# Transformer layer: three-branch attention, gated spatial mixing and convolutional gated feed-forward

A Trainium2 kernel in Tile, and a series of changes to it. Each change is traced through the code, then its result is given.

The kernel streams weight chunks through three `wraw` slots on the `nc.sync` queue, splits each into a high and a low `F32R` part in three `whi` and three `wlo` slots, and forms every projection from three TensorE matmuls per product. After the first, which uses `misc` banks, projection panels accumulate over the feature dimension in four PSUM banks tagged `pb0` to `pb3`, while short-lived results use four `misc` banks. Work that follows a panel, such as head norms, transposes and compression, is queued by `later` and written into the code of the next panel by `tick`. Attention runs over 16 units of one head group and one query block, with filler matmuls of the output projection between the steps, and the feed-forward network follows in four chunks. Semaphores and slot waits are generated from the tile accesses, so data dependencies and slot releases order the engines.

## The inputs

The reference program's inputs, by name, type and shape:

~~~text
x: float32 [1, 512, 2048]
attn_norm_w: float32 [2048]
w_in: float32 [2048, 4656]
q_norm_w: float32 [64]
k_norm_w: float32 [3, 64]
cmp_pos: float32 [2, 32, 64]
cmp_w1: float32 [2, 2048, 256]
cmp_w2: float32 [2, 256, 64]
gmlp_ln_w: float32 [1024]
gmlp_ln_b: float32 [1024]
spatial_w: float32 [8, 128, 128]
spatial_b: float32 [8, 128]
w_out: float32 [2048, 2048]
ffn_norm_w: float32 [2048]
w_up: float32 [2048, 11264]
conv_w: float32 [3, 11264]
conv_b: float32 [11264]
w_down: float32 [5632, 2048]
~~~

## The kernel

This version passes the check below.

~~~python
from contextlib import ExitStack
import numpy as np
import concourse.bass as bass
import concourse.tile as tile
from concourse import mybir
from concourse.masks import make_identity
from concourse._compat import with_exitstack
F32 = mybir.dt.float32
F32R = mybir.dt.float32r
I32 = mybir.dt.int32
AF = mybir.ActivationFunctionType
ALU = mybir.AluOpType
PSUM = bass.MemoryType.PSUM
DRAM = bass.MemoryType.DRAM
P = 128
T = 512
D = 2048
KT = D // P
NH, NG, R, DH = 16, 4, 4, 64
NCMP, CS, CB = 31, 16, 32
FF = 5632
FT = FF // P
NEG = -1e34
FLOOR = -1e31
SLOPES = np.power(2.0, -8.0 * np.arange(1, NH + 1) / NH).astype(np.float32)
S1, S2, S3 = 368, 320, 384
FILL = (1, 4, 2, 1)
CHUNKS = (12, 12, 10, 10)
@with_exitstack
def layer(ctx: ExitStack, tc: tile.TileContext, xT, xtok, anw, fnw, w_kc, w_zv, w_zu, w_s1, w_s2, w_s3,
          w_q, cw1, cw2, cpos, qnw, knw, lnw, lnb, spw, spb, woa, wob, wu, wd, cv, dtab, ctab, out):
    nc = tc.nc
    V, A, G, TE = nc.vector, nc.scalar, nc.gpsimd, nc.tensor
    def pool(name, bufs=1, side=None, **kw):
        return tc.tile_pool(name=name, bufs=bufs, side=side, reuse_waits="tile", **kw)
    const = ctx.enter_context(pool("const"))
    ctx_b = ExitStack()
    ctx_g = ExitStack()
    acst = ctx_b.enter_context(pool("acst", side="right"))
    ident = const.tile([P, P], F32, name="ident")
    make_identity(nc, ident)
    ones = const.tile([P, 1], F32, name="ones")
    V.memset(ones, 1.0)
    anw_s = acst.tile([P, KT], F32, name="anw_s")
    G.dma_start(anw_s, anw)
    warm = const.tile([P, 1], F32, name="warm")
    A.activation(warm, ones, AF.Gelu_apprx_tanh)
    fnw_s = const.tile([P, KT], F32, name="fnw_s")
    G.dma_start(fnw_s, fnw)
    cv_s = const.tile([P, 2 * FT, 4], F32, name="cv_s")
    G.dma_start(cv_s, cv)
    qnw_s = acst.tile([P, NH, DH], F32, name="qnw_s")
    G.dma_start(qnw_s[:, 0], qnw.to_broadcast([P, DH]))
    for h in range(NH - 1, -1, -1):
        G.tensor_scalar(qnw_s[:, h], qnw_s[:, 0], float(np.float32(DH ** -0.5 / float(SLOPES[h]))), None, op0=ALU.mult)
    dist = acst.tile([P, T], F32, name="dist")
    G.dma_start(dist, dtab)
    cdist = acst.tile([P, 4, 32], F32, name="cdist")
    G.dma_start(cdist, ctab)
    knw_s = acst.tile([P, 3, DH], F32, name="knw_s")
    for i in range(3):
        G.dma_start(knw_s[:, i], knw[i:i + 1].to_broadcast([P, DH]))
    cpos_s = acst.tile([P, 2, 16], F32, name="cpos_s")
    G.dma_start(cpos_s, cpos)
    gates = acst.tile([P, 4, 48], F32, name="gates")
    rstd = const.tile([P, 4], F32, name="rstd")
    rrow = const.tile([P, T], F32, name="rrow")
    small = ctx.enter_context(pool("small", 2))
    def rsqrt(dst, x):
        n = x.free_size() if hasattr(x, "free_size") else x.shape[-1]
        t = small.tile([P, 32], F32, tag="nt", name="nt")[:, :n]
        ti = small.tile([P, 32], I32, tag="nti", name="nti")[:, :n]
        y = small.tile([P, 32], F32, tag="ny", name="ny")[:, :n]
        V.tensor_scalar(ti, x.bitcast(I32), 1, None, op0=ALU.logical_shift_right)
        V.tensor_scalar(y.bitcast(I32), ti, -1.0, float(0x5F3759DF), op0=ALU.mult, op1=ALU.add)
        for i in range(3):
            V.tensor_tensor(t, x, y, op=ALU.mult)
            V.tensor_tensor(t, t, y, op=ALU.mult)
            V.tensor_scalar(t, t, -0.5, 1.5, op0=ALU.mult, op1=ALU.add)
            V.tensor_tensor(y if i < 2 else dst, y, t, op=ALU.mult)
    def mean_rsqrt(dst, ss, n, eps):
        m = small.tile([P, 32], F32, tag="nm", name="nm")[:, :ss.shape[-1]]
        V.tensor_scalar(m, ss, 1.0 / n, eps, op0=ALU.mult, op1=ALU.add)
        rsqrt(dst, m)
    wraw = ctx.enter_context(pool("wraw", 3))
    wsp = ctx.enter_context(pool("wsp", 3))
    chunks = []
    for j in range(8):
        chunks.append((w_kc[j], 1024))
    for p, n in ((0, 6), (1, 2)):
        for j in range(n):
            chunks.append((w_zv[p, j], 1024))
        for j in range(4):
            chunks.append((cw1[p, j], 1024))
        for j in range(n, 8):
            chunks.append((w_zv[p, j], 1024))
    for p in range(2):
        for j in range(8):
            chunks.append((w_zu[p, j], 1024))
    for p in range(2):
        for j in range(8):
            chunks.append((w_q[p, j], 1024))
    for w, n in ((w_s1, S1), (w_s2, S2), (w_s3, S3)):
        for j in range(8):
            chunks.append((w[j], 2 * n))
    for f in range(16):
        chunks.append((wob[f], 1024))
    for p in range(4):
        for j in range(4):
            chunks.append((woa[p, j], 1024))
    f0 = 0
    for c in CHUNKS:
        for p in range(f0 // 2, (f0 + c) // 2):
            for j in range(8):
                chunks.append((wu[p, j], 1024))
        for p in range(4):
            for j in range(f0 // 2, (f0 + c) // 2):
                chunks.append((wd[p, j], 1024))
        f0 += c
    raws, splits = [], []
    st = {"i": 0}
    def load_next(parts=1):
        if len(raws) < len(chunks):
            ap, n = chunks[len(raws)]
            t = wraw.tile([P, 1024], F32, tag="wraw", name="wraw")[:, :n]
            for i in range(parts):
                s = slice(n * i // parts, n * (i + 1) // parts)
                nc.sync.dma_start(t[:, s], ap[:, s])
            raws.append((t, n))
    def split_part(t, n, hi, lo, j, parts, eng):
        s = slice(n * j // parts, n * (j + 1) // parts)
        A.copy(hi[:, s], t[:, s])
        eng.tensor_tensor(lo[:, s], t[:, s], hi[:, s].bitcast(F32), op=ALU.subtract)
    def split_next(parts=0):
        i = len(splits)
        if i < len(chunks):
            while len(raws) < min(i + 2, len(chunks)):
                load_next()
            t, n = raws[i]
            hi = wsp.tile([P, 1024], F32R, tag="whi", name="whi")[:, :n]
            lo = wsp.tile([P, 1024], F32R, tag="wlo", name="wlo")[:, :n]
            if not parts:
                parts = 2 if i == 0 else 1
                for j in range(parts):
                    split_part(t, n, hi, lo, j, parts, V)
            splits.append((hi, lo))
            return t, n, hi, lo
    def next_w():
        i = st["i"]
        st["i"] += 1
        while len(splits) < min(i + 2, len(chunks)):
            split_next()
        return splits[i]
    pend = []
    def later(n, fn, *a):
        pend.append([n, fn, a])
    def tick():
        for e in list(pend):
            e[0] -= 1
            if e[0] <= 0:
                pend.remove(e)
                e[1](*e[2])
    def mm3(o, ah, al, bh, bl, start, stop):
        TE.matmul(o, ah, bh, start=start, stop=False)
        TE.matmul(o, ah, bl, start=False, stop=False)
        TE.matmul(o, al, bh, start=False, stop=stop)
    def panel_fm(banks, hs, nk, hook=None):
        for j in range(nk // 2):
            hi, lo = next_w()
            for c in range(4):
                for k in range(2):
                    kt = 2 * j + k
                    w = slice(k * 512 + c * 128, k * 512 + c * 128 + 128)
                    mm3(banks[c], hi[:, w], lo[:, w], hs[kt][0], hs[kt][1], kt == 0, kt == nk - 1)
            if hook:
                hook(j)
            tick()
    def panel_tm(banks, hs, n, hook=None):
        for j in range(8):
            hi, lo = next_w()
            for t in range(4):
                s = slice(t * 128, t * 128 + 128)
                for k in range(2):
                    kt = 2 * j + k
                    w = slice(k * n, k * n + n)
                    o = banks[t][:, :n]
                    TE.matmul(o, hs[kt][0][:, s], hi[:, w], start=kt == 0, stop=False)
                    TE.matmul(o, hs[kt][0][:, s], lo[:, w], start=False, stop=False)
                    TE.matmul(o, hs[kt][1][:, s], hi[:, w], start=False, stop=kt == 15)
            if hook:
                hook(j)
            tick()
    def split(dh, dl, x, eng=None):
        A.copy(dh, x)
        (eng or V).tensor_tensor(dl, x, dh.bitcast(F32), op=ALU.subtract)
    KC = [acst.tile([P, P], F32R, name=f"kc{i}") for i in range(2)]
    VC = acst.tile([32, NG, P], F32R, name="vc")
    dram = ctx.enter_context(pool("dram", space=DRAM))
    QD = [dram.tile([P, R, T], F32R, name=f"qd{g}") for g in range(NG)]
    KD = [dram.tile([P, NG, 4, 2, P], F32R, name=f"kd{i}") for i in range(2)]
    VD = [dram.tile([P, 1024], F32R, name=f"vd{g}") for g in range(NG)]
    AD = [dram.tile([P, 4, 4, P], F32R, name=f"ad{g}") for g in range(NG)]
    with pool("h") as hp, \
            pool("pan", space=PSUM) as pan, \
            pool("mis", 4, space=PSUM) as mis:
        def newpanel():
            return [pan.tile([P, T], F32, tag=f"pb{i}", name=f"pb{i}") for i in range(4)]
        def row_bcast():
            b = pan.tile([P, T], F32, tag="pb3", name="rowb")
            for t in range(4):
                TE.transpose(b[:, t * 128:(t + 1) * 128], rstd[:, t:t + 1].to_broadcast([P, P]), ident)
            A.copy(rrow, b)
        H = []
        for k in range(KT):
            H.append((hp.tile([P, T], F32R, name=f"hh{k}"), hp.tile([P, T], F32R, name=f"hl{k}")))
        gm = ExitStack()
        gm1 = gm.enter_context(pool("gm1"))
        v_s = gm1.tile([P, 4, 1024], F32, name="v_s")
        vsum = gm1.tile([P, 2, 4], F32, name="vsum")
        with pool("cmp") as cp, pool("xin", 3) as xin:
            banks = [mis.tile([P, T], F32, tag="misc", name=f"kv{i}") for i in range(4)]
            ssq = cp.tile([P, 4, 2], F32, name="ssq")
            def load_x(j):
                x2 = xin.tile([P, 2, T], F32, tag="x2", name="x2")
                for k in range(2):
                    nc.sync.dma_start(x2[:, k], xT[j, :, k * T:(k + 1) * T])
                    if j == 0 and k == 0:
                        load_next(2)
                if j == 0:
                    load_next()
                for k in range(2):
                    kt = 2 * j + k
                    A.activation(H[kt][0], x2[:, k], AF.Copy, scale=anw_s[:, kt:kt + 1])
                    V.scalar_tensor_tensor(H[kt][1], x2[:, k], anw_s[:, kt:kt + 1], H[kt][0].bitcast(F32),
                                           op0=ALU.mult, op1=ALU.subtract)
            def sumsq(i):
                t, hf = divmod(i, 2)
                xt = xin.tile([P, 1024], F32, tag="xt", name="xt", bufs=2)
                G.dma_start(xt, xtok[t * 128:(t + 1) * 128, hf * 1024:(hf + 1) * 1024])
                A.activation(xt, xt, AF.Square, accum_out=ssq[:, t, hf:hf + 1])
            load_x(0)
            load_x(1)
            def hook(j):
                if j + 2 < 8:
                    load_x(j + 2)
                sumsq(j)
            panel_fm(banks, H, KT, hook)
            BLK = [None, None]
            z = cp.tile([P, 16 * NG], F32, name="z")
            V.memset(z, 0.0)
            def blocks(v, banks):
                bh = cp.tile([P, 16, NG, 32], F32R, tag="bh", name="bh", bufs=2)
                bl = cp.tile([P, 16, NG, 32], F32R, tag="bl", name="bl", bufs=2)
                for b in (bh, bl):
                    V.tensor_copy(b[:, :, :, 31], z.rearrange("p (a b) -> p a b", a=16))
                for f in range(2):
                    raw = cp.tile([P, T], F32, tag="raw", name="raw", bufs=2)
                    V.tensor_tensor(raw, banks[2 * v + f], rrow, op=ALU.mult)
                    for gp in range(2):
                        g = 2 * f + gp
                        rg = cp.tile([P, T], F32, tag="rg", name="rg", bufs=2)
                        src = raw[gp * 64:(gp + 1) * 64]
                        A.copy(rg[0:64], src)
                        A.copy(rg[64:128, :T - 1], src[:, 1:])
                        rv = rg.rearrange("p (n l s) -> p l n s", l=CS // 2, s=2)
                        bt = cp.tile([P, 2, 8, 31], F32, tag="bt", name="bt")
                        for i in range(2):
                            V.tensor_tensor(bt[:, i], rv[:, :, i:i + NCMP, 0],
                                            cpos_s[:, v, 8 * i:8 * i + 8].rearrange("p (l o) -> p l o", o=1)
                                            .to_broadcast([P, 8, NCMP]), op=ALU.add)
                        bt = bt.rearrange("p i l n -> p (i l) n")
                        A.copy(bh[:, :, g, :31], bt)
                        V.tensor_tensor(bl[:, :, g, :31], bt, bh[:, :, g, :31].bitcast(F32), op=ALU.subtract)
                BLK[v] = bh, bl
            def stat():
                s4 = small.tile([P, 4], F32, name="s4")
                V.tensor_tensor(s4, ssq[:, :, 0], ssq[:, :, 1], op=ALU.add)
                mean_rsqrt(rstd, s4, D, 1e-6)
            stat()
            row_bcast()
            for v in range(2):
                later(1 + v, blocks, v, banks)
            def compress(v):
                bh, bl = BLK[v]
                o = mis.tile([P, T], F32, tag="misc", name="co")[:, :256]
                for j in range(4):
                    hi, lo = next_w()
                    for k in range(4):
                        l2 = 4 * j + k
                        w = slice(k * 256, k * 256 + 256)
                        ah = bh[:, l2].rearrange("p g n -> p (g n)")
                        al = bl[:, l2].rearrange("p g n -> p (g n)")
                        TE.matmul(o, ah, hi[:, w], start=l2 == 0, stop=False)
                        TE.matmul(o, ah, lo[:, w], start=False, stop=False)
                        TE.matmul(o, al, hi[:, w], start=False, stop=l2 == 15)
                ge = cp.tile([P, 256], F32, tag="ge", name="ge", bufs=2)
                A.activation(ge, o, AF.Gelu_apprx_tanh)
                w2 = cp.tile([P, 2, DH], F32, tag="w2", name="w2")
                G.dma_start(w2, cw2[v].rearrange("p (k d) -> p k d", k=2))
                w2h = cp.tile([P, 2, DH], F32R, tag="w2h", name="w2h", bufs=2)
                w2l = cp.tile([P, 2, DH], F32R, tag="w2l", name="w2l", bufs=2)
                split(w2h, w2l, w2)
                later(1, compress2, v, ge, w2h, w2l)
            def compress2(v, ge, w2h, w2l):
                tb = mis.tile([P, T], F32, tag="misc", name="ct")
                for k in range(2):
                    TE.transpose(tb[:, k * 128:(k + 1) * 128], ge[:, k * 128:(k + 1) * 128], ident)
                gh = cp.tile([P, 256], F32R, tag="gh", name="gh")
                gl = cp.tile([P, 256], F32R, tag="gl", name="gl")
                split(gh, gl, tb[:, :256])
                later(1, compress3, v, gh, gl, w2h, w2l)
            def compress3(v, gh, gl, w2h, w2l):
                o2 = mis.tile([P, T], F32, tag="misc", name="co2")[:, :DH]
                for k in range(2):
                    s = slice(k * 128, k * 128 + 128)
                    TE.matmul(o2, gh[:, s], w2h[:, k], start=k == 0, stop=False)
                    TE.matmul(o2, gh[:, s], w2l[:, k], start=False, stop=False)
                    TE.matmul(o2, gl[:, s], w2h[:, k], start=False, stop=k == 1)
                if v == 0:
                    cs = small.tile([P, 1], F32, name="cs")
                    sq = cp.tile([P, DH], F32, tag="sq", name="sq")
                    A.activation(sq, o2, AF.Square, accum_out=cs)
                    cr = small.tile([P, 1], F32, name="cr")
                    mean_rsqrt(cr, cs, DH, 1e-6)
                    kd = cp.tile([P, 2, DH], F32, tag="kd", name="kd")
                    for i in range(2):
                        V.scalar_tensor_tensor(kd[:, i], o2, cr, knw_s[:, 0], op0=ALU.mult, op1=ALU.mult)
                    later(1, compress4, kd)
                else:
                    vt = cp.tile([P, P], F32R, tag="vt", name="vt")
                    split(vt[:, :DH], vt[:, DH:], o2)
                    for g in range(NG):
                        A.copy(VC[:, g], vt[g * 32:(g + 1) * 32].bitcast(F32))
            def compress4(kd):
                tk = mis.tile([P, T], F32, tag="misc", name="ctk")[:, :P]
                TE.transpose(tk, kd.rearrange("p a d -> p (a d)"), ident)
                split(KC[0], KC[1], tk)
            for p in range(2):
                banks = newpanel()
                panel_tm(banks, H, 512, lambda j: compress(p) if j == (5, 1)[p] else None)
                for t in range(4):
                    A.activation(v_s[:, t, p * 512:(p + 1) * 512], banks[t], AF.Gelu_apprx_tanh,
                                 scale=rstd[:, t:t + 1], accum_out=vsum[:, p, t:t + 1])
        bp = ctx_g.enter_context(pool("b", side="right"))
        BB = [[bp.tile([P, T], F32R, name=f"bb{f}_{i}") for i in range(2)] for f in range(8)]
        with pool("ln") as gp:
            lnw_s = gp.tile([P, 1024], F32, name="lnw_s")
            G.dma_start(lnw_s, lnw.to_broadcast([P, 1024]))
            lnb_s = gp.tile([P, 1024], F32, name="lnb_s")
            G.dma_start(lnb_s, lnb.to_broadcast([P, 1024]))
            mu = gp.tile([P, 4], F32, name="mu")
            nmu = gp.tile([P, 4], F32, name="nmu")
            vss = gp.tile([P, 4], F32, name="vss")
            vr = gp.tile([P, 4], F32, name="vr")
            V.tensor_tensor(mu, vsum[:, 0], vsum[:, 1], op=ALU.add)
            V.tensor_scalar(nmu, mu, -1.0 / 1024, None, op0=ALU.mult)
            V.tensor_scalar(mu, mu, 1.0 / 1024, None, op0=ALU.mult)
            for t in range(4):
                jk = gp.tile([P, 1024], F32, tag="jk", name="jk")
                A.activation(jk, v_s[:, t], AF.Square, bias=nmu[:, t:t + 1], accum_out=vss[:, t:t + 1])
            mean_rsqrt(vr, vss, 1024, 1e-5)
            for t in range(4):
                V.tensor_scalar(v_s[:, t], v_s[:, t], mu[:, t:t + 1], vr[:, t:t + 1], op0=ALU.subtract,
                                op1=ALU.mult)
                V.tensor_tensor(v_s[:, t], v_s[:, t], lnw_s, op=ALU.mult)
                V.tensor_tensor(v_s[:, t], v_s[:, t], lnb_s, op=ALU.add)
        with pool("gm2") as gp:
            spb_s = gp.tile([P, 8, P], F32, name="spb_s")
            G.dma_start(spb_s.rearrange("p g t -> p (g t)"), spb.to_broadcast([P, 1024]))
            wth = gp.tile([P, 8, P], F32R, name="wth")
            wtl = gp.tile([P, 8, P], F32R, name="wtl")
            for i in range(2):
                gs = slice(4 * i, 4 * i + 4)
                wt = gp.tile([P, 4, P], F32, tag="wt", name="wt")
                G.dma_start(wt, spw[:, gs])
                G.affine_select(out=wt, in_=wt, pattern=[[0, 4], [1, P]], compare_op=ALU.is_ge, fill=0.0, base=0,
                                channel_multiplier=-1)
                split(wth[:, gs], wtl[:, gs], wt)
            vmix = gp.tile([P, 8, T], F32, name="vmix")
            def mix(g):
                vh = gp.tile([P, 4, P], F32R, tag="vh", name="vh", bufs=2)
                vl = gp.tile([P, 4, P], F32R, tag="vl", name="vl", bufs=2)
                split(vh, vl, v_s[:, :, g * 128:(g + 1) * 128])
                o = mis.tile([P, T], F32, tag="misc", name="mo")
                for n in range(4):
                    mm3(o[:, n * 128:(n + 1) * 128], vh[:, n], vl[:, n], wth[:, g], wtl[:, g], True, True)
                V.tensor_tensor(vmix[:, g].rearrange("p (n t) -> p n t", n=4), o.rearrange("p (n t) -> p n t", n=4),
                                spb_s[:, g:g + 1].to_broadcast([P, 4, P]), op=ALU.add)
            for p in range(2):
                banks = newpanel()
                def hook(j):
                    if p == 0 and j >= 4:
                        mix(2 * (j - 4))
                        mix(2 * (j - 4) + 1)
                panel_fm(banks, H, KT, hook)
                for c in range(4):
                    f = 4 * p + c
                    u = gp.tile([P, T], F32, tag="u", name="u", bufs=2)
                    V.tensor_tensor(u, banks[c], rrow, op=ALU.mult)
                    A.activation(u, u, AF.Gelu_apprx_tanh)
                    V.tensor_tensor(u, u, vmix[:, f], op=ALU.mult)
                    split(BB[f][0], BB[f][1], u)
        gm.close()
        def heads_norm(y, n, w):
            x, sq = y[:, :, 1], y[:, :, 0]
            ss = small.tile([P, 32], F32, tag="hss", name="hss")[:, :n]
            V.tensor_tensor(sq, x, x, op=ALU.mult)
            V.tensor_reduce(ss, sq, axis=mybir.AxisListType.X, op=ALU.add)
            r = small.tile([P, 32], F32, tag="hr", name="hr")[:, :n]
            mean_rsqrt(r, ss, DH, 1e-6)
            V.tensor_tensor(x, x, r.rearrange("p (n o) -> p n o", o=1).to_broadcast([P, n, DH]), op=ALU.mult)
            V.tensor_tensor(x, x, w, op=ALU.mult)
        def evac(tk, banks, n):
            ys = []
            for t in range(4):
                y = tk.tile([P, n, 2, DH], F32, tag="y", name="y", bufs=4)
                A.activation(y[:, :, 1], banks[t][:, :n * DH].rearrange("p (h d) -> p h d", d=DH), AF.Copy,
                             scale=rstd[:, t:t + 1])
                ys.append(y)
            return ys
        grp0 = ctx_g.enter_context(pool("grp0", side="right"))
        def group_tiles(pl):
            return (pl.tile([P, R, T], F32R, tag="qt", name="qt"),
                    [pl.tile([P, 4, 2, P], F32R, tag=f"k{i}", name=f"k{i}") for i in range(2)],
                    pl.tile([P, 4, 2, P], F32R, tag="vt", name="vt"))
        def load_q(g, t):
            G.dma_start(t[0], QD[g])
        def load_k(g, t):
            for i in range(2):
                G.dma_start(t[1][i], KD[i][:, g])
        def load_v(g, t):
            G.dma_start(t[2].rearrange("p k b c -> p (k b c)"), VD[g])
        first = group_tiles(grp0)
        with pool("tokq") as tk:
            def queries(q, t, p):
                heads_norm(q, 8, qnw_s[:, p * 8:p * 8 + 8])
                A.copy(q[:, :, 0].bitcast(F32R), q[:, :, 1])
                V.tensor_tensor(q[:, :, 1], q[:, :, 1], q[:, :, 0], op=ALU.subtract)
            def queries_t(q, t, p):
                for gl in range(2):
                    o = mis.tile([P, T], F32, tag="misc", name="qo")
                    for r in range(R):
                        TE.transpose(o[:, r * 128:(r + 1) * 128], q[:, gl * 4 + r].rearrange("p a d -> p (a d)"),
                                     ident)
                    g = 2 * p + gl
                    dst = first[0][:, :, t * 128:(t + 1) * 128] if g == 0 else tk.tile([P, R, P], F32R, tag="qs",
                                                                                     name="qs", bufs=4)
                    ov = o.rearrange("p (r c) -> p r c", r=R)
                    if gl:
                        A.copy(dst, ov)
                    else:
                        V.tensor_copy(dst, ov)
                    if g:
                        nc.sync.dma_start(QD[g][:, :, t * 128:(t + 1) * 128].bitcast(F32), dst.bitcast(F32))
            for p in range(2):
                banks = newpanel()
                panel_tm(banks, H, 512)
                for t, y in enumerate(evac(tk, banks, 8)):
                    later(t + 1, queries, y, t, p)
                    later(t + 3, queries_t, y, t, p)
            banks = newpanel()
            panel_tm(banks, H, S1)
        with pool("tok") as tk:
            VT = tk.tile([P, NG - 1, 4, 2, P], F32R, name="vt")
            def vsplit(t, src, g0, n, br):
                s = src.rearrange("p (g d) -> p g d", d=DH)
                if g0 == 0:
                    vsplit1(t, first[2][:, t, br:br + 1], s[:, :1])
                    g0, n, s = 1, n - 1, s[:, 1:]
                if n:
                    vsplit1(t, VT[:, g0 - 1:g0 - 1 + n, t, br], s)
            def vsplit1(t, dst, s):
                A.activation(dst[:, :, :DH], s, AF.Copy, scale=rstd[:, t:t + 1])
                V.scalar_tensor_tensor(dst[:, :, DH:], s, rstd[:, t:t + 1], dst[:, :, :DH].bitcast(F32),
                                       op0=ALU.mult, op1=ALU.subtract)
            def keys(kd, t, br):
                heads_norm(kd, NG, knw_s[:, 1 + br:2 + br].to_broadcast([P, NG, DH]))
                A.copy(kd[:, :, 0], kd[:, :, 1])
            def keys_t(kd, t, br):
                o = mis.tile([P, T], F32, tag="misc", name="ko")
                for g in range(NG):
                    TE.transpose(o[:, g * 128:(g + 1) * 128], kd[:, g].rearrange("p a d -> p (a d)"), ident)
                kh, kl = [tk.tile([P, NG, P], F32R, tag=f"ks{i}", name=f"ks{i}", bufs=2) for i in range(2)]
                split(kh, kl, o.rearrange("p (g c) -> p g c", g=NG))
                for i, k in enumerate((kh, kl)):
                    G.dma_start(KD[i][:, 1:, t, br], k[:, 1:])
                    G.tensor_copy(first[1][i][:, t, br], k[:, 0].bitcast(F32))
            for t, y in enumerate(evac(tk, banks, NG)):
                later(t + 1, keys, y, t, 0)
                later(t + 3, keys_t, y, t, 0)
            for t in range(4):
                A.activation(gates[:, t], banks[t][:, 256:304], AF.Copy, scale=rstd[:, t:t + 1])
                vsplit(t, banks[t][:, 304:368], 0, 1, 0)
            A.activation(gates, gates, AF.Tanh, scale=0.5)
            V.tensor_scalar(gates, gates, 0.5, 0.5, op0=ALU.mult, op1=ALU.add)
            banks = newpanel()
            panel_tm(banks, H, S2)
            for t, y in enumerate(evac(tk, banks, NG)):
                later(t + 1, keys, y, t, 1)
                later(t + 3, keys_t, y, t, 1)
            for t in range(4):
                vsplit(t, banks[t][:, 256:320], 1, 1, 0)
            banks = newpanel()
            panel_tm(banks, H, S3)
            for t in range(4):
                vsplit(t, banks[t][:, 0:128], 2, 2, 0)
                vsplit(t, banks[t][:, 128:384], 0, 4, 1)
            for g in range(1, NG):
                G.dma_start(VD[g], VT[:, g - 1].rearrange("p k b c -> p (k b c)"))
    res_p = ctx.enter_context(pool("res"))
    X1 = [res_p.tile([P, T], F32, name=f"x1_{f}") for f in range(KT)]
    with pool("att") as ap, pool("ps_s", 3, space=PSUM) as pss, pool("ps_t", 3, space=PSUM) as pst, \
            pool("ps_o", 1, space=PSUM) as pso, pool("ps_f", 1, space=PSUM) as psf:
        def load_group(g):
            t = group_tiles(ap if g % 2 else grp0)
            load_q(g, t)
            load_k(g, t)
            load_v(g, t)
            return t
        class Unit:
            def __init__(self, g, qb, grp):
                self.g, self.qb, self.grp = g, qb, grp
                self.nk = (qb + 1) * 128
                self.qs = slice(qb * 128, qb * 128 + 128)
            def start(self):
                qt = self.grp[0]
                self.mx = ap.tile([P, R, 4], F32, tag="mx", name="mx", bufs=2)
                self.sm = ap.tile([P, 3, R], F32, tag="sm", name="sm", bufs=2)
                self.mc = ap.tile([P, R], F32, tag="mc", name="mc", bufs=2)
                self.ps = ps = pss.tile([P, T], F32, tag="s", name="pc")[:, :128]
                for r in range(R):
                    for i in range(2):
                        TE.matmul(ps[:, r * 32:(r + 1) * 32], qt[:, r, self.qs], KC[i][:, g * 32:(g + 1) * 32],
                                  start=i == 0, stop=i == 1)
            def soft_c(self):
                g, qb, ps = self.g, self.qb, self.ps
                self.pc = pc = ap.tile([P, R, 32], F32, tag="pcs", name="pcs", bufs=2)
                for r in range(R):
                    V.tensor_tensor_reduce(out=pc[:, r], in0=ps[:, r * 32:(r + 1) * 32], in1=cdist[:, qb],
                                           scale=-float(SLOPES[g * 4 + r]), scalar=-FLOOR, op0=ALU.add, op1=ALU.min,
                                           accum_out=self.mc[:, r:r + 1])
                V.tensor_tensor(pc, self.mc.rearrange("p (r o) -> p r o", o=1).to_broadcast([P, R, 32]), pc,
                                op=ALU.subtract)
                A.activation(pc, pc, AF.Exp)
                V.tensor_reduce(self.sm[:, 0], pc, axis=mybir.AxisListType.X, op=ALU.add)
                self.pb = [ap.tile([P, R, T], F32, tag="pb", name="pb", bufs=4)[:, :, :self.nk] for _ in range(2)]
            def scores(self, r):
                qt, kt, vt = self.grp
                qb = self.qb
                self.s = []
                for b in range((qb + 2) // 2):
                    k0, k1 = 2 * b, min(2 * b + 2, qb + 1)
                    n = k1 - k0
                    s = pss.tile([P, T], F32, tag="s", name="s")[:, :n * 256]
                    for i in range(2):
                        TE.matmul(s, qt[:, r, self.qs], kt[i][:, k0:k1].rearrange("p k b c -> p (k b c)"),
                                  start=i == 0, stop=i == 1)
                    self.s.append(s.rearrange("p (k r c) -> p k r c", r=2, c=128))
            def soft(self, r):
                qb, pb = self.qb, self.pb
                nb = len(self.s)
                mx = self.mx[:, r]
                for b, sv in enumerate(self.s):
                    k0, k1 = 2 * b, min(2 * b + 2, qb + 1)
                    n = k1 - k0
                    c0 = T - self.nk + k0 * 128
                    for br in range(2):
                        V.tensor_tensor_reduce(
                            out=pb[br][:, r, k0 * 128:k1 * 128].rearrange("p (k c) -> p k c", c=128),
                            in0=sv[:, :, br], in1=dist[:, c0:c0 + n * 128].rearrange("p (k c) -> p k c", c=128),
                            scale=-float(SLOPES[self.g * 4 + r]), scalar=mx[:, 2 + br:3 + br] if b else 3e38,
                            op0=ALU.add, op1=ALU.min,
                            accum_out=mx[:, br:br + 1] if b == nb - 1 else mx[:, 2 + br:3 + br])
            def exp(self, r):
                pb, mx = self.pb, self.mx[:, r]
                for br in range(2):
                    A.activation(pb[br][:, r], pb[br][:, r], AF.Exp, bias=mx[:, br:br + 1], scale=-1.0,
                                 accum_out=self.sm[:, 1 + br, r:r + 1])
            def norm(self):
                g, qb, sm, pc = self.g, self.qb, self.sm, self.pc
                V.tensor_scalar(sm, sm, 1e-30, None, op0=ALU.max)
                V.reciprocal(sm, sm)
                V.tensor_tensor(sm, sm, gates[:, qb, g * 12:(g + 1) * 12].rearrange("p (r b) -> p b r", b=3),
                                op=ALU.mult)
                V.tensor_tensor(pc, pc, sm[:, 0].rearrange("p (r o) -> p r o", o=1).to_broadcast([P, R, 32]),
                                op=ALU.mult)
                for k in range(qb + 1):
                    for br in range(2):
                        t = self.pb[br][:, :, k * 128:(k + 1) * 128]
                        G.tensor_tensor(t, t, sm[:, 1 + br].rearrange("p (r o) -> p r o", o=1).to_broadcast([P, R, P]),
                                        op=ALU.mult)
                self.todo = [(32, [pc[:, r] for r in range(R)], VC[:, g])]
                for k in range(qb + 1):
                    for br in range(2):
                        self.todo.append((P, [self.pb[br][:, r, k * 128:(k + 1) * 128] for r in range(R)],
                                          self.grp[2][:, k, br]))
            def part(self, i):
                c = {3: (0, 1, 2, 3, 3), 5: (0, 1, 3, 4, 5), 7: (0, 1, 3, 5, 7), 9: (0, 1, 4, 7, 9)}[len(self.todo)]
                return range(c[i], c[i + 1])
            def flip(self, i):
                rows, srcs, vw = self.todo[i]
                pt = pst.tile([P, T], F32, tag="pt", name="pt")
                for r in range(R):
                    TE.transpose(pt[:rows, r * 128:(r + 1) * 128], srcs[r], ident)
                ph = ap.tile([P, T], F32R, tag="ph", name="ph", bufs=3)
                pl = ap.tile([P, T], F32R, tag="pl", name="pl", bufs=3)
                split(ph[:rows], pl[:rows], pt[:rows])
                self.todo[i] = rows, ph, pl, vw
            def values(self, i):
                rows, ph, pl, vw = self.todo[i]
                if i == 0:
                    self.o = pso.tile([P, T], F32, tag="o", name="o")
                TE.matmul(self.o, vw, ph[:rows], start=i == 0, stop=False)
                TE.matmul(self.o, vw, pl[:rows], start=False, stop=i == len(self.todo) - 1)
            def fold1(self):
                self.fo = ap.tile([P, T], F32, tag="fo", name="fo")
                A.copy(self.fo[64:128], self.o[64:128])
            def fold2(self):
                self.af = af = ap.tile([P, 2, P], F32, tag="af", name="af")
                ov = self.o.rearrange("p (f r c) -> p f r c", f=2, r=2)
                fv = self.fo.rearrange("p (f r c) -> p f r c", f=2, r=2)
                for r in range(2):
                    V.tensor_tensor(af[r * 64:(r + 1) * 64], ov[0:64, :, r], fv[64:128, :, r], op=ALU.add)
            def fold3(self):
                at = ap.tile([P, 4, P], F32R, tag="at", name="at", bufs=1)
                split(at[:, 0:2], at[:, 2:4], self.af)
                nc.sync.dma_start(AD[self.g][:, :, self.qb].bitcast(F32), at.bitcast(F32))
        def filler():
            for f in range(KT):
                nc.sync.dma_start(X1[f], xT[f // 2, :, (f % 2) * T:(f % 2 + 1) * T])
                bank = psf.tile([P, T], F32, tag="f", name="f")
                hi, lo = splits[st["i"]]
                st["i"] += 1
                nxt = split_next(2)
                for k in range(8):
                    if k in (1, 4):
                        split_part(*nxt, k // 4, 2, V if f == KT - 1 else G)
                    w = slice(k * 128, k * 128 + 128)
                    mm3(bank, hi[:, w], lo[:, w], BB[k][0], BB[k][1], k == 0, k == 7)
                    yield (X1[f], bank) if k == 7 else None
        fill = filler()
        def add(x):
            if x:
                V.tensor_tensor(x[0], x[1], x[0], op=ALU.add)
        def slot(u, r, n):
            cur = unit(u)
            old, part = (unit(u - 2), 3) if r == 0 else (unit(u - 1), r - 1)
            items = list(old.part(part)) if old else []
            for i in items[:2] if r != 1 else ():
                old.flip(i)
            done = unit(u - 2)
            if r == 1 and done:
                done.fold1()
            if cur:
                if r == 0:
                    cur.start()
                cur.scores(r)
            last = (cur, r - 1) if r else (unit(u - 1), 3)
            if last[0]:
                last[0].exp(last[1])
            x = None
            for _ in range(n):
                add(x)
                x = next(fill, None)
            if cur:
                if r == 0:
                    cur.soft_c()
                cur.soft(r)
            add(x)
            if r == 0 and unit(u - 1):
                unit(u - 1).norm()
            if r == 1 and done:
                done.fold2()
            if r == 2 and done:
                done.fold3()
            if r == 1 and old:
                old.flip(0)
                return
            for i in items[2:]:
                old.flip(i)
            if r == 2 and old:
                old.values(0)
            for i in items:
                old.values(i)
        def unit(u):
            return U[u] if 0 <= u < len(U) else None
        units = [(g, qb) for g in range(NG) for qb in range(4)]
        grps = [first] + [None] * 3
        U = []
        while len(splits) < st["i"] + 1:
            split_next()
        with tc.manual_schedule(engines={mybir.EngineType.SP, mybir.EngineType.PE, mybir.EngineType.DVE, mybir.EngineType.Activation}):
            for _ in range(8):
                add(next(fill))
            for u in range(len(units) + 2):
                if u < len(units):
                    g, qb = units[u]
                    U.append(Unit(g, qb, grps[g]))
                for r in range(R if u <= len(units) else 3):
                    slot(u, r, FILL[r] if u < 12 else FILL[r] // 2 + (r == 0))
                    if u < len(units) and qb == 1 and r == 2 and g + 1 < NG:
                        grps[g + 1] = load_group(g + 1)
            for x in fill:
                add(x)
    ctx_g.close()
    sacc = ctx.enter_context(pool("sacc")).tile([P, T], F32, name="sacc")
    with pool("ps1", 2, space=PSUM) as pan:
        def newpanel():
            return [pan.tile([P, T], F32, tag=f"pb{i}", name=f"pb{i}") for i in range(4)]
        xw = ctx.enter_context(pool("xw"))
        XW = [[xw.tile([P, T], F32R, name=f"x{i}{k}") for i in "hl"] for k in range(KT)]
        def ffn_in(k):
            xh, xl = XW[k]
            A.activation(xh, X1[k], AF.Copy, scale=fnw_s[:, k:k + 1])
            V.scalar_tensor_tensor(xl, X1[k], fnw_s[:, k:k + 1], xh.bitcast(F32), op0=ALU.mult, op1=ALU.subtract)
        with ctx_b, pool("a", side="right") as apool, pool("sq", 2) as sp:
            CAT = []
            for g in range(NG):
                t = apool.tile([P, 4, T], F32R, name=f"a{g}")
                G.dma_start(t.rearrange("p a t -> p (a t)"), AD[g].rearrange("p a b c -> p (a b c)"))
                for f in range(2):
                    CAT.append((t[:, f], t[:, 2 + f]))
            for p in range(4):
                banks = newpanel()
                panel_fm(banks, CAT, 8)
                for c in range(4):
                    f = 4 * p + c
                    V.tensor_tensor(X1[f], banks[c], X1[f], op=ALU.add)
                    if f == 0:
                        A.activation(sacc, X1[f], AF.Square)
                    else:
                        sq = sp.tile([P, T], F32, tag="sq", name="sq")
                        A.activation(sq, X1[f], AF.Square)
                        G.tensor_tensor(sacc, sacc, sq, op=ALU.add)
                    ffn_in(f)
        with pool("g", 12) as gpool, pool("cv") as cvp:
            def rstd2(j):
                if j == 4:
                    b = pan.tile([P, T], F32, tag="pb0", name="sb")
                    for t in range(4):
                        TE.matmul(b[:, t:t + 1], sacc[:, t * 128:(t + 1) * 128], ones, start=True, stop=True)
                    mean_rsqrt(rstd, b[:, :4], D, 1e-6)
                if j == 6:
                    b = pan.tile([P, T], F32, tag="pb0", name="sb2")
                    for t in range(4):
                        TE.transpose(b[:, t * 128:(t + 1) * 128], rstd[:, t:t + 1].to_broadcast([P, P]), ident)
                    A.copy(rrow, b)
            HN = [cvp.tile([P, 2 + T], F32, name=f"hn{i}") for i in range(4)]
            for t in HN:
                V.memset(t[:, 0:2], 0.0)
            f0 = 0
            for ci, c in enumerate(CHUNKS):
                GT = []
                for p in range(f0 // 2, (f0 + c) // 2):
                    banks = newpanel()
                    panel_fm(banks, XW, KT, rstd2 if p == 0 else None)
                    for i in range(2):
                        f = 2 * p + i
                        y = []
                        for half in range(2):
                            w = cv_s[:, half * FT + f]
                            hn = HN[2 * i + half]
                            V.tensor_tensor(hn[:, 2:], banks[2 * i + half], rrow, op=ALU.mult)
                            a = cvp.tile([P, T], F32, tag="ya", name="ya", bufs=3)
                            A.activation(a, hn[:, 2:], AF.Identity, scale=w[:, 2:3], bias=w[:, 3:4])
                            V.scalar_tensor_tensor(a, hn[:, 1:1 + T], w[:, 1:2], a, op0=ALU.mult, op1=ALU.add)
                            V.scalar_tensor_tensor(a, hn[:, 0:T], w[:, 0:1], a, op0=ALU.mult, op1=ALU.add)
                            y.append(a)
                        A.activation(y[0], y[0], AF.Silu)
                        V.tensor_tensor(y[0], y[0], y[1], op=ALU.mult)
                        gh = gpool.tile([P, T], F32R, tag="gh", name="gh")
                        gl = gpool.tile([P, T], F32R, tag="gl", name="gl")
                        split(gh, gl, y[0])
                        GT.append((gh, gl))
                for p in range(4):
                    banks = newpanel()
                    panel_fm(banks, GT, c)
                    for i in range(4):
                        f = 4 * p + i
                        V.tensor_tensor(X1[f], banks[i], X1[f], op=ALU.add)
                        if ci == len(CHUNKS) - 1:
                            nc.sync.dma_start(out[f], X1[f])
                f0 += c
def _distance_tables():
    d = np.arange(128)[:, None] + 384 - np.arange(T)[None, :]
    t = np.arange(T).reshape(4, 128, 1).transpose(1, 0, 2)
    n = np.arange(32)
    c = t - (n * CS + 15.5)
    ok = (n * CS + CB - 1 <= t) & (n < NCMP)
    return np.where(d >= 0, -d, NEG).astype(np.float32), np.where(ok, -c, NEG).astype(np.float32)
def _layout(i):
    def panels(w, n):
        k, m = w.shape
        return w.reshape(k // 256, 2, P, m // n, n).transpose(3, 0, 2, 1, 4).reshape(m // n, k // 256, P, 2 * n)
    f = {k: np.asarray(v) for k, v in i.items()}
    x = f["x"][0]
    w = f["w_in"]
    z = {}
    z["xT"] = panels(np.ascontiguousarray(x.T), T)[0]
    z["xtok"] = x
    z["anw"] = f["attn_norm_w"].reshape(KT, P).T
    z["fnw"] = f["ffn_norm_w"].reshape(KT, P).T
    q, kc, vc, ks, vs, kw, vw, gt, zz = np.split(w, [1024, 1280, 1536, 1792, 2048, 2304, 2560, 2608], axis=1)
    z["w_kc"] = panels(np.concatenate([kc, vc], 1), 512)[0]
    z["w_zv"] = panels(zz[:, 1024:], 512)
    z["w_zu"] = panels(zz[:, :1024], 512)
    z["w_s1"] = panels(np.concatenate([ks, gt, vs[:, :64]], 1), S1)[0]
    z["w_s2"] = panels(np.concatenate([kw, vs[:, 64:128]], 1), S2)[0]
    z["w_s3"] = panels(np.concatenate([vs[:, 128:], vw], 1), S3)[0]
    z["w_q"] = panels(q, 512)
    z["cw1"] = f["cmp_w1"].reshape(2, 4, 4, P, 256).transpose(0, 1, 3, 2, 4).reshape(2, 4, P, 1024)
    z["cw2"] = f["cmp_w2"].reshape(2, 2, P, DH).transpose(0, 2, 1, 3).reshape(2, P, 2 * DH)
    z["cpos"] = f["cmp_pos"].reshape(2, 16, P).transpose(2, 0, 1)
    z["qnw"] = f["q_norm_w"].reshape(1, DH)
    z["knw"] = f["k_norm_w"]
    z["lnw"] = f["gmlp_ln_w"].reshape(1, 1024)
    z["lnb"] = f["gmlp_ln_b"].reshape(1, 1024)
    z["spw"] = f["spatial_w"].transpose(2, 0, 1)
    z["spb"] = f["spatial_b"].reshape(1, 1024)
    z["woa"] = panels(f["w_out"][:1024], 512)
    z["wob"] = f["w_out"][1024:].reshape(8, P, KT, P).transpose(2, 1, 0, 3).reshape(KT, P, 1024)
    up = f["w_up"].reshape(D, 2, FT // 2, 2, P).transpose(0, 2, 3, 1, 4).reshape(D, 2 * FF)
    z["wu"] = panels(up, 512)
    z["wd"] = panels(f["w_down"], 512)
    z["cv"] = np.concatenate([f["conv_w"], f["conv_b"][None]], 0).reshape(4, 2 * FT, P).transpose(2, 1, 0)
    z["dtab"], z["ctab"] = _distance_tables()
    return z
_INS = ["xT", "xtok", "anw", "fnw", "w_kc", "w_zv", "w_zu", "w_s1", "w_s2", "w_s3", "w_q", "cw1", "cw2", "cpos",
        "qnw", "knw", "lnw", "lnb", "spw", "spb", "woa", "wob", "wu", "wd", "cv", "dtab", "ctab"]
def build(nc, shapes):
    args = [nc.dram_tensor(f"in_{n}_dram", shapes[n], F32, kind="ExternalInput").ap() for n in _INS]
    args.append(nc.dram_tensor("out_0_dram", (KT, P, T), F32, kind="ExternalOutput").ap())
    with tile.TileContext(nc) as tc:
        layer(tc, *args)
def kernel(**inputs):
    import concourse.bacc as _bacc
    from concourse.bass_utils import run_bass_kernel_spmd as _run
    nc = _bacc.Bacc("TRN2", target_bir_lowering=False, num_devices=1)
    z = {k: np.ascontiguousarray(v) for k, v in _layout(inputs).items()}
    build(nc, {k: v.shape for k, v in z.items()})
    r = _run(nc, [{f"in_{n}_dram": z[n] for n in _INS}], core_ids=[0])
    o = r.results[0]["out_0_dram"]
    return np.ascontiguousarray(o.reshape(D, T).T).reshape(1, T, D)
~~~

## The check

Each version is built for the chip and then run in the instruction-level simulator with its race detector on. The run must end, and the outputs must be finite and agree with the reference within bounds. A version can fail by a data race (a PSUM bank conflict among them), a semaphore race, a deadlock, NaN or inf, wrong values, a read of memory that it has not written, or a refusal by the build. The simulator fills memory that was never written with NaN and refuses most reads of bytes that still belong to an earlier tile. Tile gives a tile its slot at its first write; tiles of one tag take their slots in the order in which the code first writes them, while other ready work may be reordered; a deadlock over slots is found when the kernel is built.

## Change 1, to the kernel above

~~~diff
--- before.py
+++ after.py
@@ -206,7 +206,7 @@
         def newpanel():
             return [pan.tile([P, T], F32, tag=f"pb{i}", name=f"pb{i}") for i in range(4)]
         def row_bcast():
-            b = pan.tile([P, T], F32, tag="pb3", name="rowb")
+            b = pan.tile([P, T], F32, tag="pb0", name="rowb")
             for t in range(4):
                 TE.transpose(b[:, t * 128:(t + 1) * 128], rstd[:, t:t + 1].to_broadcast([P, P]), ident)
             A.copy(rrow, b)
@@ -235,7 +235,7 @@
                                            op0=ALU.mult, op1=ALU.subtract)
             def sumsq(i):
                 t, hf = divmod(i, 2)
-                xt = xin.tile([P, 1024], F32, tag="xt", name="xt", bufs=2)
+                xt = xin.tile([P, 1024], F32, tag="x2", name="xt")
                 G.dma_start(xt, xtok[t * 128:(t + 1) * 128, hf * 1024:(hf + 1) * 1024])
                 A.activation(xt, xt, AF.Square, accum_out=ssq[:, t, hf:hf + 1])
             load_x(0)
~~~

The change gives the `rowb` tile in `row_bcast` the tag `pb0` instead of `pb3`, and makes the `xt` tiles of `sumsq` share the three `x2` slots of `load_x`. Two things are to be checked: whether each `x2` slot is released without waiting on a tile written later in that shared order, and whether `rrow` is copied from `rowb` before the next panel's `banks[0]` takes `pb0`.

`load_x` and `sumsq` now write one tag in the order x2(0), x2(1), x2(2), xt(0), x2(3), xt(1), on to x2(7), xt(5), xt(6), xt(7). That is 16 tiles of 4096 bytes per partition over the three slots of `pool("xin", 3)`. An x2 tile is read by `A.activation(H[kt][0], x2[:, k], AF.Copy, ...)` and by `V.scalar_tensor_tensor`, which write `H` tiles with slots of their own. An xt tile is read by its in-place `AF.Square`, which writes itself and one column of `ssq`. Each release needs the tile's own load and, for x2, `anw_s`; none needs a tile written later in the tag.

`row_bcast()` stands directly after `stat()` and before the `newpanel()` of the `w_zv` loop, and the first panel's banks came from `mis`. `rowb` is therefore the first tile written in `pb0`. Its four transposes need `rstd`, built from the eight `ssq` columns, and `ident`. The only slot is released by `A.copy(rrow, b)`, so the first matmul of `banks[0]` follows that copy.

Verdict: it passes the check.

Result: the version passed the check.

## Change 2, to the kernel above

This one passes the check and is taken as given; some later changes start from it.

~~~diff
--- before.py
+++ after.py
@@ -450,8 +450,8 @@
                         A.copy(dst, ov)
                     else:
                         V.tensor_copy(dst, ov)
-                    if g:
-                        nc.sync.dma_start(QD[g][:, :, t * 128:(t + 1) * 128].bitcast(F32), dst.bitcast(F32))
+                    if 2 * p + gl:
+                        nc.sync.dma_start(QD[2 * p + gl][:, :, t * 128:(t + 1) * 128].bitcast(F32), dst.bitcast(F32))
             for p in range(2):
                 banks = newpanel()
                 panel_tm(banks, H, 512)
~~~

## Change 3, to the kernel above

~~~diff
--- before.py
+++ after.py
@@ -413,7 +413,7 @@
         def evac(tk, banks, n):
             ys = []
             for t in range(4):
-                y = tk.tile([P, n, 2, DH], F32, tag="y", name="y", bufs=4)
+                y = tk.tile([P, n, 2, DH], F32, tag="y", name="y", bufs=3)
                 A.activation(y[:, :, 1], banks[t][:, :n * DH].rearrange("p (h d) -> p h d", d=DH), AF.Copy,
                              scale=rstd[:, t:t + 1])
                 ys.append(y)
~~~

The change lowers the number of slots for the `y` tiles in `evac` from four to three, while each call still fills four. Two things are to be checked: whether the deferred readers of the first `y` can finish without waiting on the write of the fourth, and whether `banks[3]` is evacuated without depending on next-panel matmuls that need the `pb3` slot.

`evac` writes four `y` tiles before any reader appears in the code, so with three slots the fourth waits for the first. The first `y` is filled from `banks[0]`. Its readers are `queries` and `queries_t`, queued by `later(t + 1, ...)` and `later(t + 3, ...)`, or `keys` and `keys_t` in the same way. They use `small` tiles, a norm weight, `ident` and `misc` banks that the copies after the transposes release; the `qs` and `ks` slots that those copies fill are released by the DMAs and copies that read them. None reads the fourth `y`, and ready work may move ahead of a write that waits for a slot, so the first slot is released.

`pb3` has one slot, held by the old `banks[3]` until it is read into the fourth `y`; in the `S1` and `S2` panels the other readers, `gates` and `vsplit`, need no `y`. The next panel's t = 3 matmuls wait for that slot and can keep weight chunks in all three `whi` slots. The transposes of the first `y` read no weight chunk and write no `pb` bank, so they do not wait for those matmuls. The first `y` is transposed, the fourth is written, and `pb3` passes on.

Verdict: it passes the check.

Result: the version passed the check.

## Change 4, to the kernel above

~~~diff
--- before.py
+++ after.py
@@ -42,7 +42,7 @@
     ones = const.tile([P, 1], F32, name="ones")
     V.memset(ones, 1.0)
     anw_s = acst.tile([P, KT], F32, name="anw_s")
-    G.dma_start(anw_s, anw)
+    nc.sync.dma_start(anw_s, anw)
     warm = const.tile([P, 1], F32, name="warm")
     A.activation(warm, ones, AF.Gelu_apprx_tanh)
     fnw_s = const.tile([P, KT], F32, name="fnw_s")
~~~

The change issues the load of `anw_s` from `nc.sync` instead of from the GpSimd queue. Two things are to be checked: whether both readers of `anw_s` in `load_x`, on ScalarE and VectorE, wait for the full completion of that DMA, and whether the `x2` and `wraw` loads issued behind it on `nc.sync` still obtain their slots and land before use.

`anw_s` is written once, by this DMA, and read in `load_x` by `A.activation(H[kt][0], x2[:, k], AF.Copy, scale=anw_s[:, kt:kt + 1])` and by the `V.scalar_tensor_tensor` that follows. Both are recorded as reads after that write of the same tile, and a semaphore wait is generated for each engine whichever queue issues the load. The Trainium skill, "DMA: Bandwidth & Descriptors", states that the full increment of 16 means all data has landed. The transfer is a plain `F32` copy of [128, 16], which the SP queue may issue. Both readers therefore see the whole tile.

`anw_s` has its own slot in `acst` and no earlier holder, so its DMA waits for nothing. Behind it, an `x2` slot is released by the two readers above, which need only `anw_s`, their own `x2` load and the `H` tile that the first of them writes; a `wraw` slot is released by `split_part`, once a `whi` and `wlo` slot is free. None of these holds back the `anw_s` load, so no circle arises. Each `x2` and `wraw` reader waits for its own load, and queue order is not relied on.

Verdict: it passes the check.

Result: the version passed the check.

## Change 5, on top of change 2

~~~diff
--- before.py
+++ after.py
@@ -206,7 +206,7 @@
         def newpanel():
             return [pan.tile([P, T], F32, tag=f"pb{i}", name=f"pb{i}") for i in range(4)]
         def row_bcast():
-            b = pan.tile([P, T], F32, tag="pb3", name="rowb")
+            b = pan.tile([P, T], F32, tag="pb0", name="rowb")
             for t in range(4):
                 TE.transpose(b[:, t * 128:(t + 1) * 128], rstd[:, t:t + 1].to_broadcast([P, P]), ident)
             A.copy(rrow, b)
@@ -277,7 +277,7 @@
                 V.tensor_tensor(s4, ssq[:, :, 0], ssq[:, :, 1], op=ALU.add)
                 mean_rsqrt(rstd, s4, D, 1e-6)
             stat()
-            row_bcast()
+            later(1, row_bcast)
             for v in range(2):
                 later(1 + v, blocks, v, banks)
             def compress(v):
@@ -413,7 +413,7 @@
         def evac(tk, banks, n):
             ys = []
             for t in range(4):
-                y = tk.tile([P, n, 2, DH], F32, tag="y", name="y", bufs=4)
+                y = tk.tile([P, n, 2, DH], F32, tag="y", name="y", bufs=3)
                 A.activation(y[:, :, 1], banks[t][:, :n * DH].rearrange("p (h d) -> p h d", d=DH), AF.Copy,
                              scale=rstd[:, t:t + 1])
                 ys.append(y)
@@ -432,6 +432,7 @@
             G.dma_start(t[2].rearrange("p k b c -> p (k b c)"), VD[g])
         first = group_tiles(grp0)
         with pool("tokq") as tk:
+            QT = [first[0]] + [tk.tile([P, 4, T], F32R, name=f"qt{g}") for g in range(1, NG)]
             def queries(q, t, p):
                 heads_norm(q, 8, qnw_s[:, p * 8:p * 8 + 8])
                 A.copy(q[:, :, 0].bitcast(F32R), q[:, :, 1])
@@ -442,9 +443,7 @@
                     for r in range(R):
                         TE.transpose(o[:, r * 128:(r + 1) * 128], q[:, gl * 4 + r].rearrange("p a d -> p (a d)"),
                                      ident)
-                    g = 2 * p + gl
-                    dst = first[0][:, :, t * 128:(t + 1) * 128] if g == 0 else tk.tile([P, R, P], F32R, tag="qs",
-                                                                                     name="qs", bufs=4)
+                    dst = QT[2 * p + gl][:, :, t * 128:(t + 1) * 128]
                     ov = o.rearrange("p (r c) -> p r c", r=R)
                     if gl:
                         A.copy(dst, ov)
~~~

The change moves `rowb` to `pb0`, defers `row_bcast` by one tick, cuts the `y` slots to three and collects transposed queries in whole `QT` tiles. Two things are to be checked: whether `rowb` can obtain `pb0` without waiting on work that itself needs `rrow`, and whether the fourth `y` of `evac` can obtain a slot without waiting on work that needs its own write.

`later(1, row_bcast)` runs at the first `tick()` of the next `panel_tm`, after the j = 0 matmuls have written `banks[0]`. `rowb` is thus second in `pb0`, which has one slot. `banks[0]` keeps it until the activation into `v_s`, after j = 7.

Chunks 14 to 17 are `cw1[0, 0]` to `cw1[0, 3]`, and j = 6 needs chunk 18. At j = 5 the hook calls `compress(0)`, whose matmuls read `bh` and `bl`. `blocks` builds these from `V.tensor_tensor(raw, banks[2 * v + f], rrow, op=ALU.mult)`, and `rrow` comes only from `A.copy(rrow, b)`. Until then the three `whi` slots stay with chunks 14, 15 and 16. Chunk 17 finds no slot, chunk 18 stands behind it, and the three `wraw` slots fill with chunks 17 to 19.

The fourth `y` gets its slot from the first one's readers, which do not need it. The circle is in the first place: `rowb` waits for `pb0`, `pb0` for j = 6, j = 6 for `whi`, `whi` for `compress(0)`, and `compress(0)` for `rrow`, which needs `rowb`.

Verdict: it deadlocks.

Result: the version deadlocked.

~~~text
DeadlockException: Deadlock detected!
Tile rowb_580 (needed by I-581, InstMatmult from kernel.py::211) is waiting for a slot of tag 'pb0' of pool 'pan' (bufs=1); all of that tag's slots are held by pb0_546.
Tile whi_855 (needed by I-857, InstTensorCopy from kernel.py::132) is waiting for a slot of tag 'whi' (without tag= or offset=, a tile's tag is its name) of pool 'wsp' (bufs=3); all of that tag's slots are held by whi_788, whi_819, whi_837.
Tile wraw_904 (needed by I-905, InstDMACopy from kernel.py::128) is waiting for a slot of tag 'wraw' (without tag= or offset=, a tile's tag is its name) of pool 'wraw' (bufs=3); all of that tag's slots are held by wraw_835, wraw_853, wraw_871.
If the tiles on a line above must be live at the same time, raise bufs= for their tag or give some of them another tag.
[cut]
~~~

## Change 6, on top of change 2

~~~diff
--- before.py
+++ after.py
@@ -206,7 +206,7 @@
         def newpanel():
             return [pan.tile([P, T], F32, tag=f"pb{i}", name=f"pb{i}") for i in range(4)]
         def row_bcast():
-            b = pan.tile([P, T], F32, tag="pb3", name="rowb")
+            b = pan.tile([P, T], F32, tag="pb0", name="rowb")
             for t in range(4):
                 TE.transpose(b[:, t * 128:(t + 1) * 128], rstd[:, t:t + 1].to_broadcast([P, P]), ident)
             A.copy(rrow, b)
@@ -413,7 +413,7 @@
         def evac(tk, banks, n):
             ys = []
             for t in range(4):
-                y = tk.tile([P, n, 2, DH], F32, tag="y", name="y", bufs=4)
+                y = tk.tile([P, n, 2, DH], F32, tag="y", name="y", bufs=3)
                 A.activation(y[:, :, 1], banks[t][:, :n * DH].rearrange("p (h d) -> p h d", d=DH), AF.Copy,
                              scale=rstd[:, t:t + 1])
                 ys.append(y)
@@ -432,6 +432,7 @@
             G.dma_start(t[2].rearrange("p k b c -> p (k b c)"), VD[g])
         first = group_tiles(grp0)
         with pool("tokq") as tk:
+            QT = [first[0]] + [tk.tile([P, 4, T], F32R, name=f"qt{g}") for g in range(1, NG)]
             def queries(q, t, p):
                 heads_norm(q, 8, qnw_s[:, p * 8:p * 8 + 8])
                 A.copy(q[:, :, 0].bitcast(F32R), q[:, :, 1])
@@ -442,9 +443,7 @@
                     for r in range(R):
                         TE.transpose(o[:, r * 128:(r + 1) * 128], q[:, gl * 4 + r].rearrange("p a d -> p (a d)"),
                                      ident)
-                    g = 2 * p + gl
-                    dst = first[0][:, :, t * 128:(t + 1) * 128] if g == 0 else tk.tile([P, R, P], F32R, tag="qs",
-                                                                                     name="qs", bufs=4)
+                    dst = QT[2 * p + gl][:, :, t * 128:(t + 1) * 128]
                     ov = o.rearrange("p (r c) -> p r c", r=R)
                     if gl:
                         A.copy(dst, ov)
~~~

The change moves `rowb` to `pb0`, cuts the `y` slots in `evac` to three and replaces the rotating `qs` tiles with whole `QT` tiles. Two things are to be checked: whether the three `QT` tiles fit in SBUF beside the pools open during `tokq`, and whether the first `y` is released by `queries_t` without any dependence on the fourth `y` being written.

`QT` adds three tiles of 4 x 512 x 4 bytes, 24 KiB per partition; three `y` slots of 4 KiB add 12, and `qs` is gone, so `tokq` takes 36 KiB. The other open pools are `h` 64, `b` 32, `wsp` 24, `grp0` 20, `wraw` 12, `acst` 11.2, `const` 4.0 and `small` 1.7 KiB, together 168.9. The Trainium skill, "SBUF — State Buffer", gives about 208 KiB usable, which leaves 39. `gm1`, with `v_s`, was closed by `gm.close()`. The tiles fit.

The first `y` is filled from `banks[0]` and read by `queries` and then by the eight transposes of `queries_t`. These need `small` tiles, `qnw_s`, `ident` and two `misc` banks, which the copies into `QT` release. No step reads the fourth `y` or writes a `pb` bank, and the same holds for `keys` and `keys_t` in `tok`, so the first slot is released while the fourth write waits. `rowb` in `pb0` closes no circle either: `row_bcast()` still precedes `newpanel()`, and `A.copy(rrow, b)` releases the bank before `banks[0]` is written.

Verdict: it passes the check.

Result: the version passed the check.
